# A change to a kernel

A Trainium2 kernel in Tile. Each change is traced through the code before it is run; then its result is given, and at the end why.

## The inputs

From the reference program:

~~~python
D_MODEL = 1024
BATCH = 1
SEQ = 2048
DEPTH = 1
DEC_BATCH = 8
DEC_SEQ = 8
PAST_LEN = 16384
PAGE_SIZE = 128
MIX_WIDTH = D_MODEL
SGU_WIDTH = MIX_WIDTH // 2
SGU_GROUPS = 8
SGU_GROUP_DIM = SGU_WIDTH // SGU_GROUPS
SGU_CHUNK = 128
RET_WIDTH = MIX_WIDTH - SGU_WIDTH
RET_HEADS = 4
RET_DK = RET_WIDTH // RET_HEADS
RET_DV = RET_WIDTH // RET_HEADS
RET_CHUNK = 128
ROPE_THETA = 10000.0
PLE_DIM = 256
RMS_EPS = 1e-6
LN_EPS = 1e-5
IN_WIDTH = 3 * SGU_WIDTH + RET_HEADS * (2 * RET_DK + 2 * RET_DV)
kernel_name = "hybrid_sgu_retention_decode_step"
_drawn_inputs = setup_inputs
def setup_inputs(seed: int = 0) -> dict:
    key = jax.random.key(seed)
    ks = jax.random.split(key, 16)
    f32 = jnp.float32
    nrm = lambda k, shape, s: jax.random.normal(k, shape, f32) * s
    return {
        "x_prompt": nrm(ks[0], (BATCH, SEQ, D_MODEL), 1.0),
        "x_sample": nrm(ks[1], (DEC_BATCH, DEC_SEQ, D_MODEL), 1.0),
        "state_ret": nrm(ks[2], (DEPTH, DEC_BATCH, RET_HEADS, RET_DK, RET_DV), 0.5),
        "p_prompt": nrm(ks[3], (DEPTH, BATCH, SEQ, PLE_DIM), 1.0),
        "p_sample": nrm(ks[4], (DEPTH, DEC_BATCH, DEC_SEQ, PLE_DIM), 1.0),
        "w_in": nrm(ks[5], (DEPTH, D_MODEL, IN_WIDTH), D_MODEL ** -0.5),
        "w_out": nrm(ks[6], (DEPTH, MIX_WIDTH, D_MODEL), MIX_WIDTH ** -0.5),
        "norm_pre": 1.0 + nrm(ks[7], (DEPTH, D_MODEL), 0.05),
        "norm_post": 1.0 + nrm(ks[8], (DEPTH, D_MODEL), 0.05),
        "sgu_w": nrm(ks[9], (DEPTH, SGU_GROUPS, SGU_CHUNK, SGU_CHUNK), SGU_CHUNK ** -0.5),
        "sgu_b": 1.0 + nrm(ks[10], (DEPTH, SGU_GROUPS, SGU_CHUNK), 0.1),
        "sgu_ln": 1.0 + nrm(ks[11], (DEPTH, SGU_WIDTH), 0.05),
        "ret_gn": 1.0 + nrm(ks[12], (DEPTH, RET_HEADS * RET_DV), 0.05),
        "w_ple_proj": nrm(ks[13], (DEPTH, PLE_DIM, D_MODEL), PLE_DIM ** -0.5),
        "w_ple_gate": nrm(ks[14], (DEPTH, D_MODEL, D_MODEL), D_MODEL ** -0.5),
    }
def setup_inputs(seed=0):
    import zlib
    import numpy as np
    out = dict(_drawn_inputs(seed))
    spreads = {}
    factors = {}
    for name, (base, spread) in spreads.items():
        noise = np.random.default_rng([zlib.crc32(name.encode()), seed]).standard_normal(out[name].shape)
        drawn = base * np.exp(spread * noise) if base else spread * noise
        out[name] = __import__('jax').numpy.asarray(drawn.astype(out[name].dtype))
    for name, factor in factors.items():
        out[name] = (out[name] * factor).astype(out[name].dtype)
    return out
~~~

## The kernel

This version passes the check below. Parts that the changes do not touch are left out, as marked.

~~~python
import heapq
import math
from contextlib import ExitStack
import numpy as np
import concourse.bacc as bacc
import concourse.bass as bass
import concourse.tile as tile
from concourse import bass_utils, mybir
from concourse._compat import with_exitstack
F32 = mybir.dt.float32
F32R = mybir.dt.float32r
BF16 = mybir.dt.bfloat16
# ... lines 13 to 15 left out
P = 128
D = 1024
KD = 8
NT = 16
TS = 64
SB = 8
SL = 8
PAST = 16384
HEADS = 4
DK = 128
G = 8
# ... lines 27 to 30 left out
SAMPLE = NT
GAMMA = [1.0 - 2.0 ** (-5.0 - h) for h in range(HEADS)]
PH_T = 104
PH_S = 114
PH_U = 74
PH_O = 138
LAG_L = 14
LAG_O = 30
LAG_D = 12
LAG_W = 14
WARM = 36
# ... lines 42 to 47 stand in the diff
        self.count = 0
        self.live = []
        self.seq = 0
        self.events = []
    def at(self, count, fn):
        self.seq += 1
        heapq.heappush(self.events, (count, self.seq, fn))
    def later(self, lag, fn):
        self.at(self.count + lag, fn)
    def start(self, gen, lag=0):
        self.seq += 1
        item = [self.count + lag, self.seq, gen]
        self.live.append(item)
        return item
# ... lines 62 to 79 left out
        while item in self.live:
# ... lines 81 to 85 left out
def hybrid_step(ctx: ExitStack, tc: tile.TileContext, a: dict):
    nc = tc.nc
    V, S, GP, PE, SY = nc.vector, nc.scalar, nc.gpsimd, nc.tensor, nc.sync
    const = ctx.enter_context(tc.tile_pool(name="const", bufs=1))
    ring = ctx.enter_context(tc.tile_pool(name="ring", bufs=SLOTS))
    work = ctx.enter_context(tc.tile_pool(name="work", bufs=2))
    ps_main = ctx.enter_context(tc.tile_pool(name="ps_main", bufs=4, space=bass.MemoryType.PSUM))
    ps_side = ctx.enter_context(tc.tile_pool(name="ps_side", bufs=4, space=bass.MemoryType.PSUM))
    dram = ctx.enter_context(tc.tile_pool(name="dram", bufs=1, space=bass.MemoryType.DRAM))
    uid = [0]
    def name(s):
        uid[0] += 1
        return f"{s}_{uid[0]}"
    def slot(label, shape, dt=F32):
        return ring.tile(shape, dt, tag="slot", name=name(label))
    def wtile(shape, dt=F32):
        return slot("W", shape, dt)
    def xhalves(shape, dt=F32, label="X"):
        return [slot(label, shape, dt) for _ in range(2)]
    def t2k(shape, dt=F32):
        return slot("t2", shape, dt)
    def t1k(shape, dt=F32):
        return slot("t1", shape, dt)
    def block_rows(n):
        return work.tile([P, D], F32, tag="bt", name=name("bt"), bufs=2)[0:n]
    def tiny(w):
        return work.tile([P, w], F32, tag="tiny", name=name("ti"), bufs=16)
    def zbank():
        return ps_main.tile([P, 512], F32, tag="z", name=name("z"))
# ... lines 115 to 123 stand in the diff
    factors = const.tile([P, 3], F32, name="factors")
    for i, v in enumerate((0.5, math.sqrt(GELU_A), GELU_C)):
        GP.memset(factors[:, i : i + 1], v)
    nhalf = const.tile([P, 2], F32, name="nhalf")
    GP.memset(nhalf, -0.5)
    zero = const.tile([P, P], BF16, name="zero")
    GP.memset(zero, 0.0)
    warm = const.tile([P, 1], F32, name="warm")
# ... lines 132 to 137 stand in the diff
    def store(dst, src, q=None):
        st.later(LAG_D, lambda: (q or SY).dma_start(out=dst, in_=src))
    def blocks(tile_, src, n):
        parts = src if isinstance(src, list) else [src]
        out = tile_.rearrange("p (b k r) -> p b k r", b=4, r=32)
        by_k, k = out.rearrange("p b k r -> p k b r"), 0
        for part in parts:
            nk = part.shape[1] // P
            V.transpose(out=by_k[:, k : k + nk], in_=part.rearrange("p (k b r) -> p k b r", b=4, r=32))
            k += nk
        return out
    def scatter(dst, src, n, qu=None):
        def go(q):
            (qu or SY).dma_start(
# ... lines 152 to 156 left out
        st.pe = True
        PE.matmul(out, lhsT=l, rhs=r, start=start, stop=stop, skip_group_check=again)
    def weight_pass(specs):
        table, steps = {}, []
        for spec in specs:
            cell = []
            def load(spec=spec, cell=cell):
                raw = wtile([P, 512])
                SY.dma_start(out=raw, in_=spec[2])
                cell.append(raw)
            def high(spec=spec, cell=cell):
                raw, sc = cell[0], spec[3]
                hi = wtile([P, 512], F32R)
                if sc is None:
                    S.copy(out=hi, in_=raw)
                else:
                    S.activation(out=hi, in_=raw, func=AF.Copy, scale=sc)
                cell.append(hi)
            def low(spec=spec, cell=cell):
                (raw, hi), sc = cell, spec[3]
                lo = wtile([P, 512], F32R)
                if sc is None:
                    V.tensor_tensor(out=lo, in0=raw, in1=f(hi), op=ALU.subtract)
                else:
                    V.scalar_tensor_tensor(out=lo, in0=raw, scalar=sc, in1=f(hi), op0=ALU.mult, op1=ALU.subtract)
                table[spec[0], spec[1]] = (hi, lo)
                cell.clear()
            steps.append((load, high, low))
        return table, steps
    def fill(steps, counts):
        for (load, high, low), c in zip(steps, counts):
            st.at(c - LAG_W, load)
            st.at(c, high)
            st.at(c + 3, low)
    def in_specs(groups):
        return [(g, k, a["w_in"][g, k], npre[:, k : k + 1]) for g in groups for k in range(KD)]
    def split_cols(raw, t, eng):
        out = []
        for h in range(2):
            r = raw[h]
            if t == SAMPLE:
                cat = slot("A", [P, 4, P], F32R)
                hi, lo, ops = cat[:, :, 0:TS], cat[:, :, TS:P], (cat,)
            else:
                hi, lo = ops = slot("A", [P, 4, P], F32R), slot("A", [P, 4, P], F32R)
            if len(r.shape) == 4:
                hi, lo = (o.rearrange("p k (a r) -> p a k r", r=32) for o in (hi, lo))
# ... lines 204 to 208 left out
    def load_xT(t):
        src = a["xsT"] if t == SAMPLE else a["xT"][t]
        raw = xhalves([P, 4, np_(t)])
        for h in range(2):
            SY.dma_start(out=raw[h], in_=src[:, 4 * h : 4 * h + 4, :])
        return raw
    def load_tok(t):
        src = a["xs"] if t == SAMPLE else a["x"][t]
        raw = xhalves([P, 512])
# ... lines 218 to 220 left out
    def main_mms(t, ops, table, g, ks, bank):
# ... lines 222 to 224 left out
        for i, k in enumerate(ks):
            first, last = i == 0, i == n - 1
# ... lines 227 to 234 left out
    def result_of(t, bank):
        yield 1
        if t != SAMPLE:
            return bank
        c = t2k([TS, 512])
        S.copy(out=c, in_=bank[TS:P, :])
        yield 3
        V.tensor_tensor(out=c, in0=bank[0:TS, :], in1=c, op=ALU.add)
        yield 3
        return c
    def rms_scale(out, ssq, n, scale):
        GP.tensor_scalar(out=out, in0=ssq, scalar1=scale, scalar2=RMS_EPS, op0=ALU.mult, op1=ALU.add)
        GP.tensor_tensor(out=out, in0=out, in1=nhalf[0:n, 0:1], op=ALU.pow)
    sgu = {}
    def sgu_weights():
        raw = xhalves([P, 4, P])
# ... lines 251 to 262 left out
        lnw = work.tile([P, 512], F32, tag="lc", name="lnw", bufs=1)
        SY.dma_start(out=lnw, in_=a["sgu_ln"])
        sgu["ln"] = lnw
    def sgu_weights_sample():
        raw = t2k([TS, G, TS])
        SY.dma_start(out=raw, in_=a["sguT_s"])
        yield 16
        V.tensor_tensor(out=raw, in0=raw, in1=mask_s.unsqueeze(1).broadcast_to([TS, G, TS]), op=ALU.mult)
# ... lines 271 to 274 left out
        S.activation(out=g, in_=src, func=AF.Square, scale=rsall[0:n, t, 4:5])
        yield 4
        V.scalar_tensor_tensor(out=g, in0=g, scalar=1.0, in1=src, op0=ALU.add, op1=ALU.mult)
        yield 4
        S.activation(out=g, in_=g, func=AF.Tanh, scale=rsall[0:n, t, 5:6])
        yield 4
        V.scalar_tensor_tensor(out=g, in0=g, scalar=1.0, in1=src, op0=ALU.add, op1=ALU.mult)
# ... lines 282 to 284 left out
    def s_post(t, part, bank):
        n = np_(t)
        src = yield from result_of(t, bank)
        rsh, s2 = rsall[0:n, t, 3:4], rsall[0:n, t, 2:3]
# ... lines 289 to 346 left out
    def sgu_batch(b):
        whi, wlo = sgu["w"]
        vh, vl = sbatch.pop(("v", b))
        us = [sbatch.pop(("u", 2 * b + j)) for j in range(2)]
# ... lines 351 to 375 left out
    def sgu_sample(uu):
# ... lines 377 to 388 left out
        scatter(mixT[SAMPLE][:, :, 0:4, :], blocks(t2k([TS, 512]), uu, TS), TS)
    def rms_of_x(t, tok):
        n = np_(t)
# ... lines 392 to 396 left out
        acc = tiny(1)[0:n]
        GP.tensor_tensor(out=acc, in0=acc2[:, 0:1], in1=acc2[:, 1:2], op=ALU.add)
        GP.tensor_scalar(out=acc, in0=acc, scalar1=1.0 / D, scalar2=RMS_EPS, op0=ALU.mult, op1=ALU.add)
        GP.tensor_tensor(out=r, in0=acc, in1=nhalf[0:n, 0:1], op=ALU.pow)
        GP.tensor_tensor(out=rsall[0:n, t, 3:6], in0=factors[0:n], in1=r.broadcast_to([n, 3]), op=ALU.mult)
# ... lines 402 to 412 stand in the diff
        t1, t2 = t2k([P, 4, 2, 64])[0:n], t2k([P, 4, 2, 64])[0:n]
        cosb = cs[0:n, 0:64].unsqueeze(1).broadcast_to([n, 8, 64])
        sinb = cs[0:n, 64:128].unsqueeze(1).broadcast_to([n, 8, 64])
        V.scalar_tensor_tensor(out=t1.rearrange("p x y c -> p (x y) c"), in0=v8, scalar=rs, in1=cosb, op0=ALU.mult, op1=ALU.mult)
        V.scalar_tensor_tensor(out=t2.rearrange("p x y c -> p (x y) c"), in0=v8, scalar=rs, in1=sinb, op0=ALU.mult, op1=ALU.mult)
        yield 6
        qk = t2k([P, 4, 2, 64])[0:n]
        GP.tensor_tensor(out=qk[:, :, 0, :], in0=t1[:, :, 0, :], in1=t2[:, :, 1, :], op=ALU.subtract)
        GP.tensor_tensor(out=qk[:, :, 1, :], in0=t1[:, :, 1, :], in1=t2[:, :, 0, :], op=ALU.add)
        qk = qk.rearrange("p x y c -> p x (y c)")
# ... lines 423 to 428 stand in the diff
        scatter(qkT, bt, n)
        yield max(0, base + PH_T - LAG_L - st.count)
        raw = t2k([P, n // 32, 4, 32])
        SY.dma_start(out=raw, in_=qkT.rearrange("a p k r -> p a k r"))
        yield LAG_L
# ... lines 434 to 443 stand in the diff
        g = t1k([P, 256])[0:n]
# ... lines 445 to 459 stand in the diff
            yield 0
        yield 1
        s = t1k([P, 2, n])[0:n]
        V.tensor_tensor(out=s, in0=ps, in1=msk, op=ALU.mult)
        ret["S", t] = s
    def r_norm(t, pr, ps, g):
        n = np_(t)
        smp = t == SAMPLE
# ... lines 468 to 477 left out
        GP.tensor_tensor(out=fc, in0=mv[:, :, 1], in1=epsd[smp][:, hs], op=ALU.add)
        GP.tensor_tensor(out=fc, in0=fc, in1=nhalf[0:n], op=ALU.pow)
        GP.tensor_scalar(out=fc, in0=fc, scalar1=rsall[0:n, t, 3:4], scalar2=None, op0=ALU.mult)
        yield 6
        o = t1k([P, 2, P])[0:n]
        for h in range(2):
            V.tensor_scalar(
                out=o[:, h, :], in0=ps[:, h, :], scalar1=mv[:, h, 0:1], scalar2=fc[:, h : h + 1],
                op0=ALU.subtract, op1=ALU.mult,
            )
        yield 3
        GP.tensor_tensor(out=o, in0=o, in1=g.rearrange("p (h e) -> p h e", h=2), op=ALU.mult)
        yield 4
# ... lines 491 to 496 stand in the diff
        for h in range(2):
# ... lines 498 to 503 stand in the diff
            S.copy(out=new, in_=pu)
        else:
            for h in range(2):
                V.scalar_tensor_tensor(
                    out=new[:, h, :], in0=old[:, h, :], scalar=GAMMA[2 * pr + h] ** P, in1=pu[:, h, :],
                    op0=ALU.mult, op1=ALU.add,
                )
        if t == NT - 1:
            yield 2
            for h in range(2):
                S.mul(out=new[:, h, :], in_=new[:, h, :], mul=GAMMA[2 * pr + h] ** -P)
            store(a["o_stp"][:, 2 * pr : 2 * pr + 2, :], new)
        else:
            ret["st"] = new
# ... lines 518 to 524 stand in the diff
            if t > 0:
                mm(po[:, h, :], T[:, h, :], old[:, h, :], True, False)
                yield 0
            mm(po[:, h, :], s[:, h, :], v[:, h, :], t == 0, True)
            yield 0
        yield from r_norm(t, pr, po, g)
    def r_sample_state(pr):
        ret["maskq"] = wtile([P, SB, TS])
        SY.dma_start(out=ret["maskq"], in_=a["maskq"])
        for h in range(2):
            sts, split = [], []
            for q in range(2):
                s = wtile([P, 4, P])
                SY.dma_start(out=s, in_=a["state"][2 * pr + h, q])
                yield 20
                S.mul(out=s, in_=s, mul=GAMMA[2 * pr + h] ** SL)
                sts.append(s)
                for j in range(2):
                    c = wtile([P, 2, 2, P], F32R)
                    i = s[:, 2 * j : 2 * j + 2, :]
                    S.copy(out=c[:, :, 0, :], in_=i)
                    yield 3
                    V.tensor_tensor(out=c[:, :, 1, :], in0=i, in1=f(c[:, :, 0, :]), op=ALU.subtract)
                    split.append(c)
            yield 4
            ret["sst", h] = (sts, split)
    def masked_queries(qs):
        out = []
        for q in range(2):
            z = wtile([P, 4, 2, TS], F32R)
            for i in range(2):
                GP.tensor_tensor(
                    out=z[:, :, i, :],
                    in0=f(qs[:, i, :]).unsqueeze(1).broadcast_to([P, 4, TS]),
                    in1=ret["maskq"][:, 4 * q : 4 * q + 4, :],
                    op=ALU.mult,
                )
            out.append(z)
# ... lines 563 to 568 stand in the diff
        for h in range(2):
            qs = wtile([P, 2, TS], F32R)
            S.copy(out=qs[:, 0, :], in_=T[:, h, :])
            yield 2
            V.tensor_tensor(out=qs[:, 1, :], in0=T[:, h, :], in1=f(qs[:, 0, :]), op=ALU.subtract)
            zs.append((yield from masked_queries(qs)))
        yield LAG_O
        s = ret.pop(("S", t))
        po = sbank().rearrange("p (h s e) -> p h s e", h=2, s=2)
        for h in range(2):
            split = ret["sst", h][1]
            for b in range(SB):
                z = zs[h][b // 4][:, b % 4].rearrange("p s r -> p (s r)")
                mm(po[:, h], z, split[b // 2][:, b % 2], b == 0, b == SB - 1)
# ... lines 583 to 588 left out
        S.copy(out=o, in_=po[TS:P])
        yield 3
        V.tensor_tensor(out=o, in0=po[0:TS], in1=o, op=ALU.add)
        V.tensor_tensor(out=o[:, :, 0, :], in0=o[:, :, 0, :], in1=o[:, :, 1, :], op=ALU.add)
# ... lines 593 to 595 left out
        S.copy(out=kc[0:TS], in_=k)
        S.copy(out=vc[0:TS, 0:2, :], in_=v)
        S.copy(out=vc[TS:P, 0:2, :], in_=v)
        yield 6
        V.tensor_tensor(out=kc[TS:P], in0=k, in1=f(kc[0:TS]), op=ALU.subtract)
        V.tensor_tensor(out=vc[0:TS, 2:4, :], in0=v, in1=f(vc[0:TS, 0:2, :]), op=ALU.subtract)
# ... lines 602 to 611 left out
        todo = [(h, q) for h in range(2) for q in range(2)]
# ... lines 613 to 618 left out
        for h, q in todo:
# ... lines 620 to 625 left out
            sts = ret["sst", h][0][q]
            flat = sts.rearrange("p b e -> p (b e)")
            V.tensor_tensor(out=flat, in0=pu, in1=flat, op=ALU.add)
            store(a["o_sts"][2 * pr + h, q], sts)
            yield 10
    PRODUCTS = {
        "m1": ("A11", "B11", "a"), "m5": ("S1", "T1", "c"), "u2": ("S2", "T2", "a"), "c12": ("S4", "B22", "c"),
# ... lines 633 to 638 stand in the diff
            raw = slot("wraw", [P, 512])
            SY.dma_start(out=raw, in_=src(c, 4 * r + k))
            raws[r, c, k] = raw
        def scaled(r, c, k):
            sc = scale and scale(4 * r + k)
            if sc is not None:
                S.mul(out=raws[r, c, k], in_=raws[r, c, k], mul=sc)
        def job(key, k, raw, needs=(), total=None):
            cell = []
            def high():
                hi = slot("W", [P, 512], F32R)
                S.copy(out=hi, in_=raw())
                cell.append(hi)
            def low():
                lo = slot("W", [P, 512], F32R)
# ... lines 654 to 678 left out
    def fast_fill(jobs, counts):
        for (loads, scales, total, high, low), c in zip(jobs, counts):
            for fn in loads:
                st.at(c - 8 - LAG_W, fn)
            for fn in scales:
                st.at(c - 9, fn)
            if total:
                st.at(c - 7, total)
            st.at(c, high)
            st.at(c + 4, low)
    class Fast:
        first = False
        order = ORDER
        def __init__(self, tiles, tab, source, post, begin, aside, more):
            self.tiles, self.tab, self.source, self.post_, self.begin_ = tiles, tab, source, post, begin
            self.aside, self.more = aside, more
            self.sample = tiles[0] == SAMPLE
            self.raw, self.ops = {}, {}
            self.length = (32 if self.sample else 84) + sum(len(c) for c in aside)
        def load(self):
            for i, h in ((0, 0), (0, 1)) if self.sample else ((0, 0), (1, 0), (1, 1), (0, 1)):
                t = self.tiles[i]
                raw = slot("X", [P, np_(t) // 32, 4, 32])
                SY.dma_start(out=raw, in_=self.source[t].rearrange("a p k r -> p a k r")[:, :, 4 * h : 4 * h + 4, :])
                self.raw[i, h] = raw
        def split(self, key, raw):
            if self.sample:
                cat = slot("A", [P, 4, P], F32R)
# ... lines 707 to 713 stand in the diff
            self.ops[key] = ops
        def total(self, x, y, op):
            out = slot("sum", [P, 4, 4, 32])
            GP.tensor_tensor(out=out, in0=x, in1=y, op=op)
            return out
        def prep(self):
            r = self.raw
            if self.sample:
                yield from self.split("A11", r[0, 0])
                yield 8
                yield from self.split("A12", r[0, 1])
                yield from self.more(self.tiles)
                return
            tot = {}
            sums = {
                "S1": lambda: self.total(r[1, 0], r[1, 1], ALU.add),
                "S2": lambda: self.total(tot["S1"], r[0, 0], ALU.subtract),
                "S4": lambda: self.total(r[0, 1], tot["S2"], ALU.subtract),
                "S3": lambda: self.total(r[0, 0], r[1, 0], ALU.subtract),
            }
            raw = {"A11": r[0, 0], "A22": r[1, 1], "A12": r[0, 1]}
            keys = [PRODUCTS[p][0] for p in self.order]
            todo = [x for x in keys if x in sums]
            for i, x in enumerate(keys):
                if todo:
                    y = todo.pop(0)
                    tot[y] = sums[y]()
                yield from self.split(x, tot[x] if x in tot else raw[x])
                yield 8
            yield from self.more(self.tiles)
        def begin(self):
# ... lines 745 to 752 left out
        def main_pair(self):
            banks, seq, fresh = {}, [], set()
            for i, p in enumerate(self.order):
# ... lines 756 to 758 left out
                for k in range(4):
                    for j in range(3):
                        def go(x=x, y=y, b=b, k=k, j=j, new=new):
# ... lines 762 to 765 left out
                            hi, lo = self.ops[x]
                            wh, wl = self.tab[y, k]
                            mm(banks[b], (hi, hi, lo)[j][:, k, :], (wh, wl, wh)[j], start and new, stop, not new)
                        seq.append((go, None))
# ... lines 770 to 773 left out
        def after(self, p, banks):
            t0, t1 = self.tiles
            c = self.parts = getattr(self, "parts", {})
            yield 1
            def copy(key, b):
                c[key] = slot("C", [P, 512])
                S.copy(out=c[key], in_=banks[b])
# ... lines 781 to 786 stand in the diff
                copy("m5", "c")
            elif p == "u2":
                copy("u2", "a")
            elif p == "c12":
                add("u2", "c", t0, 1)
# ... lines 792 to 801 stand in the diff
            def after(i):
                yield 1
                if i in (1,):
                    return
                b = banks[(0, None, 1, 0)[i]]
                o = slot("C", [TS, 512])
                S.copy(out=o, in_=b[TS:P, :])
                yield 3
                V.tensor_tensor(out=o, in0=b[0:TS, :], in1=o, op=ALU.add)
                if i == 0:
                    c["m1"] = o
                    return
                yield 3
                if i == 2:
                    V.tensor_tensor(out=o, in0=o, in1=c["m1"], op=ALU.add)
                    yield 3
                yield from self.post_(SAMPLE, 1 if i == 2 else 0, o)
            for i, (x, y, b) in enumerate(plan):
                for k in range(4):
                    for j in range(2):
                        def go(i=i, x=x, y=y, b=b, k=k, j=j):
                            self.need(x)
                            first, last = i < 2 and k == 0 and j == 0, k == 3 and j == 1
                            if first:
                                banks[b] = zbank()
                            mm(banks[b], self.ops[x][0][:, k, :], self.tab[y, k][j], first, last, i >= 2)
                        seq.append((go, None))
                seq[-1] = (seq[-1][0], lambda i=i: st.start(after(i)))
# ... lines 830 to 835 stand in the diff
        n = np_(t)
        if part == 0:
            c1["acc", t] = tiny(2)[0:n]
        acc = c1["acc", t]
        c1[part, t] = src
        junk = t2k([P, 512])[0:n]
        S.activation(out=junk, in_=src, func=AF.Square, accum_out=acc[:, part : part + 1])
        if part == 0:
# ... lines 844 to 846 left out
        GP.tensor_tensor(out=r, in0=acc[:, 0:1], in1=acc[:, 1:2], op=ALU.add)
# ... lines 848 to 862 left out
    def c2_begin(tiles):
        def load():
            for t in tiles:
                for g in (1, 0):
                    tl = slot("x2", [P, 512])[0 : np_(t)]
                    SY.dma_start(out=tl, in_=x2d[t][:, 512 * g : 512 * g + 512])
                    c2["x2", t, g] = tl
        st.later(40 if 15 in tiles else 68, load)
    def c2_operands(tiles):
        raws = []
# ... lines 873 to 877 left out
        for t, raw in zip(tiles, raws):
            z = slot("A", [P, 2, 2, P], F32R)
            if t == SAMPLE:
                hi, lo, ops = z[:, 0, :, 0:TS], z[:, 0, :, TS:P], (z[:, 0],)
            else:
                hi, lo = ops = z[:, 0], z[:, 1]
# ... lines 884 to 890 left out
        S.activation(out=th, in_=th, func=AF.Tanh, scale=0.5)
# ... lines 892 to 906 left out
    def ple_products(t, g):
        seq, bank = [], [None]
        for k in range(2):
            for j in range(2 if t == SAMPLE else 3):
                def go(k=k, j=j):
                    ops = c2["p", t]
# ... lines 913 to 920 left out
    class Unit:
        def __init__(self, kind, tiles, tables, pr=None):
            self.kind, self.tiles, self.tab, self.pr = kind, tiles, tables, pr
            self.raw, self.ops = {}, {}
            self.first = False
            full = tiles[0] != SAMPLE
            self.length = {"S": 72 if full else 48, "R": 48 if full else 32, "C": 48 if full else 32}[kind] * len(tiles)
        def load(self):
            for t in self.tiles:
                if self.kind == "C":
                    self.raw[t] = xhalves([P, np_(t) // 32, 4, 32])
                    for h in range(2):
                        src = mixT[t].rearrange("a p k r -> p a k r")[:, :, 4 * h : 4 * h + 4, :]
                        SY.dma_start(out=self.raw[t][h], in_=src)
# ... lines 935 to 942 stand in the diff
                else:
                    self.raw["tok", t] = load_tok(t)
        def prep(self):
            for t in self.tiles:
                self.ops[t] = yield from split_cols(self.raw.pop(t), t, GP if self.kind == "S" else V)
                if self.kind == "S":
                    yield 2
                    yield from rms_of_x(t, self.raw["tok", t])
                    if t == SAMPLE:
                        st.start(sgu_weights_sample())
        def begin(self):
            if self.kind == "C":
                t = self.tiles[0]
                def load():
                    c1["tok", t] = load_tok(t)
                st.later(20, load)
        def main(self):
            kind, seq = self.kind, []
            def group(t, ops, g, ks, post, new_bank=zbank):
                bank = [None]
                mms = main_mms(t, ops, self.tab, g, ks, bank)
                first = mms[0]
                def begin():
# ... lines 966 to 984 left out
            elif kind == "C":
                t = self.tiles[0]
                for g in range(2):
                    seq += group(t, opsof(t), g, range(KD), lambda b, g=g: c1_post(t, g, b))
            else:
                t, pr = self.tiles[0], self.pr
                seq += group(t, opsof(t), 3 + 2 * pr, range(KD), lambda b: r_qk(t, pr, b))
                seq += group(t, opsof(t), 4 + 2 * pr, range(KD), lambda b: r_vg(t, pr, b))
            return seq
    class _Lazy:
        def __init__(self, d, k):
            self.d, self.k = d, k
        def __getitem__(self, i):
            return self.d[self.k] if i == 0 else None
    order = list(range(8)) + [SAMPLE] + list(range(8, NT))
    pairs = [[2 * j, 2 * j + 1] for j in range(NT // 2)]
    tabS, fillS = weight_pass(in_specs([1, 0, 2]))
# ... lines 1002 to 1019 stand in the diff
        if tiles[0] == SAMPLE:
            before = [(SAMPLE, 1), (SAMPLE, 0)]
        else:
            t0, t1 = tiles
            before = [(t0, 1), (t1, 1), (t1, 0), (t0, 0)]
        if j == 8:
# ... lines 1026 to 1032 stand in the diff
        c += u.length
    with tc.manual_schedule(engines={ENG.PE, ENG.SP, ENG.Activation, ENG.DVE, ENG.Pool}):
        idle = sbank()
        for _ in range(WARM):
            PE.matmul(idle[:, 0:P], lhsT=zero, rhs=zero, start=True, stop=True)
        u0 = units[0]
        for t in u0.tiles:
            u0.ops[t] = [(slot("A", [P, 4, P], F32R), slot("A", [P, 4, P], F32R)) for _ in range(2)]
        def x_part(t, q):
            s = slice(2 * q, 2 * q + 2)
            raw = t1k([P, 2, P])
            SY.dma_start(out=raw, in_=a["xT"][t, :, s, :])
            hi, lo = u0.ops[t][q // 2]
# ... lines 1046 to 1048 left out
        for q in range(4):
            for j in range(2):
                load, high, low = fillS[2 * q + j]
# ... lines 1052 to 1057 left out
            x_part(u0.tiles[2], q)
# ... lines 1059 to 1061 left out
        for j in range(16):
            st.at(F_A * j + F_0, fillS[8 + j][0])
            st.at(F_A * j + F_B + F_0, fillS[8 + j][1])
            st.at(F_A * j + F_B + F_0 + 3, fillS[8 + j][2])
        for j in range(3):
            st.at(24 + 14 * j, lambda j=j: first_rms(j))
        st.at(66, sgu_norm)
        for j, key in enumerate(list(specs)[1:]):
# ... lines 1070 to 1098 stand in the diff
            elif i == 2:
                lead = begin[u] - 202, begin[u] - begin[units[1]]
            else:
                lead = begin[u] - begin[units[i - 2]], begin[u] - begin[units[i - 1]]
            st.at(begin[u] - lead[0], u.load)
            st.at(begin[u] - lead[1], lambda u=u: start_prep(u))
        for i, u in enumerate(units):
            assert st.count == begin[u]
            if isinstance(u, Unit) and i:
                st.finish(u.prepping)
            u.begin()
# ... lines 1110 to 1115 left out
def host_layout(x_prompt, x_sample, state_ret, p_prompt, p_sample, w_in, w_out, norm_pre, norm_post,
                sgu_w, sgu_b, sgu_ln, ret_gn, w_ple_proj, w_ple_gate):
    c = np.ascontiguousarray
    A = lambda v: np.asarray(v)
    x = A(x_prompt)[0].reshape(NT, P, D)
    xs = A(x_sample).reshape(TS, D)
    arr = {}
    arr["x"] = c(x)
    arr["xs"] = c(xs)
    arr["xT"] = c(x.reshape(NT, P, KD, P).transpose(0, 3, 2, 1))
    arr["xsT"] = c(xs.reshape(TS, KD, P).transpose(2, 1, 0))
    w = A(w_in)[0]
    groups = [w[:, 0:512], w[:, 512:1024], w[:, 1024:1536]]
    for pr in range(2):
        q0, k0, v0, g0 = (1536 + 512 * i + 256 * pr for i in range(4))
        groups.append(np.concatenate([w[:, q0 : q0 + 256], w[:, k0 : k0 + 256]], axis=1))
        groups.append(np.concatenate([w[:, v0 : v0 + 256], w[:, g0 : g0 + 256]], axis=1))
    arr["w_in"] = c(np.stack([g.reshape(KD, P, 512) for g in groups]))
    cols2 = lambda m: c(A(m)[0].reshape(-1, P, 2, 512).transpose(2, 0, 1, 3))
# ... lines 1135 to 1141 stand in the diff
    sb = A(sgu_b)[0]
    arr["sbias"] = c(sb.T)
    arr["sbias_s"] = c(np.tile(sb[:, :SL].T, (SB, 1)))
    s0 = A(state_ret)[0]
    arr["state"] = c(s0.reshape(2, 4, HEADS, DK, DK).transpose(2, 0, 3, 1, 4))
    arr["pT"] = c(A(p_prompt)[0, 0].reshape(NT, P, 2, P).transpose(0, 3, 2, 1))
    arr["psT"] = c(A(p_sample)[0].reshape(TS, 2, P).transpose(2, 1, 0))
    return arr
def constants():
    arr = {}
    ex = -np.arange(64, dtype=np.float32) / np.float32(64)
    inv = (10000.0 ** ex.astype(np.float64)).astype(np.float32)
    cs = np.zeros((NT + 1, P, P), np.float32)
# ... lines 1155 to 1161 left out
    tril = (j[:, None] <= j[None, :]).astype(np.float32)
# ... lines 1163 to 1165 left out
    same = s[:, None] // SL == s[None, :] // SL
# ... lines 1167 to 1169 left out
    cols = np.zeros((P, 16), np.float64)
# ... lines 1171 to 1203 left out
~~~

## The check

Each version is built for the chip and then run in the instruction-level simulator with its race detector on. The run must end, and the outputs must be finite and agree with the reference within bounds. A version can fail by a data race, a semaphore race, a deadlock, NaN or inf, wrong values, a read of memory that it has not written, or a refusal by the build. The simulator fills memory that was never written with NaN and refuses most reads of bytes that still belong to an earlier tile. Tile gives a tile its slot at its first write; tiles of one tag take their slots in the order in which the code first writes them, while other ready work may be reordered; a deadlock over slots is found when the kernel is built.

## Change 1, to the kernel above

~~~diff
--- before.py
+++ after.py
@@ -42,6 +42,7 @@
 F_A = 7
 F_B = 20
 F_0 = 10
+F_U = 22
 SLOTS = 101
 class Stream:
     def __init__(self):
@@ -115,9 +116,9 @@
     def sbank():
         return ps_side.tile([P, 512], F32, tag="s", name=name("s"))
     f = lambda ap: ap.bitcast(F32)
-    specs = dict(npre=[P, KD], mask=[P, HEADS, P], tril=[P, P], cols=[P, 16], sbias=[P, G], sbias_s=[TS, G], mask_s=[TS, TS], maskb=[P, SB])
+    specs = dict(npre=[P, KD], mask=[P, HEADS, P], tril=[P, P], cols=[P, 16], sbias=[P, G], retgn=[P, 4], sbias_s=[TS, G], mask_s=[TS, TS], maskb=[P, SB])
     cst = {k: const.tile(s, F32, name="c_" + k) for k, s in specs.items()}
-    npre, mask, tril, cols, sbias, sbias_s, mask_s, maskb = (cst[k] for k in specs)
+    npre, mask, tril, cols, sbias, retgn, sbias_s, mask_s, maskb = (cst[k] for k in specs)
     wk = {False: cols[:, 0:4], True: cols[0:TS, 4:8]}
     epsd = {False: cols[:, 8:12], True: cols[0:TS, 12:16]}
     rsall = const.tile([P, NT + 1, 6], F32, name="rsall")
@@ -132,6 +133,9 @@
     S.activation(out=warm, in_=nhalf[:, 0:1], func=AF.Tanh)
     mixT = [dram.tile([4 if t < NT else 2, P, KD, 32], F32, name=f"mixT{t}") for t in range(NT + 1)]
     x2T = [dram.tile([4 if t < NT else 2, P, KD, 32], F32, name=f"x2T{t}") for t in range(NT + 1)]
+    xsum = [
+        {k: [dram.tile([P, 4, P], F32, name=f"x{k}{j}{i}") for i in "hl"] for k in ("S1", "S2", "S3", "S4")} for j in range(NT // 2)
+    ]
     x2d = [dram.tile([P if t < NT else TS, D], F32, name=f"x2d{t}") for t in range(NT + 1)]
     st = Stream()
     np_ = lambda t: TS if t == SAMPLE else P
@@ -402,11 +406,11 @@
         GP.tensor_scalar(out=rsall[0:n, t, 1:2], in0=acc, scalar1=4.0 * LN_EPS, scalar2=None, op0=ALU.mult)
         GP.tensor_tensor(out=rsall[0:n, t, 2:3], in0=rsall[0:n, t, 3:4], in1=rsall[0:n, t, 3:4], op=ALU.mult)
     ret = {}
-    def r_qk(t, pr, bank):
+    def r_qk(t, pr, bank, done=False):
         base = st.count - 24
         n = np_(t)
         smp = t == SAMPLE
-        src = (yield from result_of(t, bank))[0:n]
+        src = (bank if done else (yield from result_of(t, bank)))[0:n]
         rs = rsall[0:n, t, 0:1]
         cs = ret.pop(("cs", t))
         v8 = src.rearrange("p (x c) -> p x c", c=64)
@@ -423,6 +427,7 @@
         w = wk[smp][:, 2 * pr : 2 * pr + 2].unsqueeze(2).broadcast_to([n, 2, P])
         GP.tensor_tensor(out=qk[:, 2:4, :], in0=qk[:, 2:4, :], in1=w, op=ALU.mult)
         ret["k", t] = qk
+        ret["at", t] = st.count
         yield 10
         bt = blocks(t2k([P, 512])[0:n], qk.rearrange("p x c -> p (x c)"), n)
         qkT = dram.tile([n // 32, P, 4, 32], F32, tag=f"qkT{n}", name=name("qkT"), bufs=4)
@@ -434,10 +439,10 @@
         T = t2k([P, 4, n])
         S.copy(out=T.rearrange("p k (a r) -> p a k r", r=32), in_=raw)
         ret["T", t] = (T, st.count + 3)
-    def r_vg(t, pr, bank):
+    def r_vg(t, pr, bank, done=False):
         n = np_(t)
         base = st.count - 48
-        src = (yield from result_of(t, bank))[0:n]
+        src = (bank if done else (yield from result_of(t, bank)))[0:n]
         rs, rsh = rsall[0:n, t, 0:1], rsall[0:n, t, 3:4]
         v = t1k([P, 2, P])[0:n]
         S.activation(out=v.rearrange("p h e -> p (h e)"), in_=src[:, 0:256], func=AF.Copy, scale=rs)
@@ -445,15 +450,16 @@
         S.activation(out=g, in_=src[:, 256:512], func=AF.Tanh, scale=rsh)
         yield 4
         V.scalar_tensor_tensor(out=g, in0=g, scalar=1.0, in1=src[:, 256:512], op0=ALU.add, op1=ALU.mult)
-        yield 2
-        GP.tensor_tensor(out=g, in0=g, in1=ret["gn"][0:n, 256 * pr : 256 * pr + 256], op=ALU.mult)
         yield max(0, base + PH_U - st.count)
+        while ("k", t) not in ret or st.count < ret["at", t] + F_U:
+            yield 2
         yield from (r_sample if t == SAMPLE else r_tile)(t, pr, v, g)
     def r_scores(t, msk):
         n = np_(t)
         while ("T", t) not in ret or st.count < ret["T", t][1]:
             yield 2
         T = ret["T", t][0]
+        ret["scored"] = st.count
         ps = sbank()[0:n, 0 : 2 * n].rearrange("p (h c) -> p h c", h=2)
         for h in range(2):
             mm(ps[:, h, :], T[:, 2 + h, :], T[:, h, :], True, True)
@@ -491,6 +497,8 @@
         bt = blocks(t1k([P, 256])[0:n], o.rearrange("p h e -> p (h e)"), n)
         scatter(mixT[t][:, :, 4 + 2 * pr : 6 + 2 * pr, :], bt, n)
     def r_tile(t, pr, v, g):
+        while ret.get(("turn", pr), 0) != t:
+            yield 2
         base = st.count - PH_U
         qk = ret.pop(("k", t))
         pu = sbank()[:, 0:256].rearrange("p (h e) -> p h e", h=2)
@@ -498,6 +506,7 @@
             mm(pu[:, h, :], qk[:, 2 + h, :], v[:, h, :], True, True)
             yield 0
         yield 1
+        ret["turn", pr] = t + 1
         old = ret.pop("st", None)
         new = t1k([P, 2, P])
         if t == 0:
@@ -518,7 +527,7 @@
         yield max(0, base + PH_S - st.count)
         yield from r_scores(t, mask[:, 2 * pr : 2 * pr + 2, :])
         T = ret.pop(("T", t))[0]
-        yield max(0, base + PH_O - st.count)
+        yield max(0, max(base + PH_O, ret["scored"] + 22) - st.count)
         s = ret.pop(("S", t))
         po = sbank()[:, 0:256].rearrange("p (h e) -> p h e", h=2)
         for h in range(2):
@@ -563,6 +572,7 @@
             yield 4
         return out
     def r_sample(t, pr, v, g):
+        yield max(0, ret["sample", pr] - st.count)
         yield from r_scores(t, mask_s.unsqueeze(1).broadcast_to([TS, 2, TS]))
         T, qk = ret.pop(("T", t))[0], ret.pop(("k", t))
         zs = []
@@ -633,6 +643,7 @@
         "u3": ("S3", "T3", "a"), "c21": ("A22", "T4", "d"), "c11": ("A12", "B21", "b"),
     }
     ORDER = ("m1", "m5", "u2", "c12", "u3", "c21", "c11")
+    RETENTION = ("m1", "m5", "c11", "u2", "c12", "c21", "u3")
     def fast_weights(src, scale=None):
         table, raws, jobs = {}, {}, []
         def load(r, c, k):
@@ -707,7 +718,8 @@
                 hi, lo, ops = cat[:, :, 0:TS], cat[:, :, TS:P], (cat,)
             else:
                 hi, lo = ops = slot("A", [P, 4, P], F32R), slot("A", [P, 4, P], F32R)
-            hi, lo = (o.rearrange("p k (a r) -> p a k r", r=32) for o in (hi, lo))
+            if raw.shape[1] != 4 or len(raw.shape) == 4:
+                hi, lo = (o.rearrange("p k (a r) -> p a k r", r=32) for o in (hi, lo))
             S.copy(out=hi, in_=raw)
             yield 4
             V.tensor_tensor(out=lo, in0=raw, in1=f(hi), op=ALU.subtract)
@@ -781,6 +793,7 @@
             def add(key, b, t, part):
                 V.tensor_tensor(out=c[key], in0=banks[b], in1=c[key], op=ALU.add)
                 st.start(self.post_(t, part, c[key]), 1)
+            late = self.order.index("c21") < self.order.index("u3")
             if p == "m1":
                 copy("m1", "a")
             elif p == "m5":
@@ -792,10 +805,12 @@
             elif p == "u3":
                 copy("u3", "a")
                 add("m5", "a", t1, 1)
-            elif p == "c21":
+                if late:
+                    add("u3", "d", t1, 0)
+            elif p == "c11":
+                add("m1", "b", t0, 0)
+            elif not late:
                 add("u3", "d", t1, 0)
-            else:
-                add("m1", "b", t0, 0)
         def main_sample(self):
             banks, seq, c = {}, [], {}
             plan = (("A11", "B11", 0), ("A11", "T1", 1), ("A12", "B22", 1), ("A12", "B21", 0))
@@ -830,6 +845,72 @@
                 if i < len(self.aside):
                     seq += self.aside[i]
             return seq
+    def spill_sums(j):
+        t0, t1 = 2 * j, 2 * j + 1
+        r0, r1 = load_xT(t0), load_xT(t1)
+        yield 20
+        s2 = slot("sum", [P, 4, P])
+        todo = [
+            ("S1", r1[1], lambda: GP.tensor_tensor(out=r1[1], in0=r1[0], in1=r1[1], op=ALU.add)),
+            ("S2", s2, lambda: GP.tensor_tensor(out=s2, in0=r1[1], in1=r0[0], op=ALU.subtract)),
+            ("S4", r0[1], lambda: GP.tensor_tensor(out=r0[1], in0=r0[1], in1=s2, op=ALU.subtract)),
+            ("S3", r0[0], lambda: GP.tensor_tensor(out=r0[0], in0=r0[0], in1=r1[0], op=ALU.subtract)),
+        ]
+        for key, raw, total in todo:
+            total()
+            yield 10
+            hi, lo = slot("A", [P, 4, P], F32R), slot("A", [P, 4, P], F32R)
+            S.copy(out=hi, in_=raw)
+            yield 6
+            V.tensor_tensor(out=lo, in0=raw, in1=f(hi), op=ALU.subtract)
+            for o, d in zip((hi, lo), xsum[j][key]):
+                store(d, f(o))
+            yield 20
+    class FastR(Fast):
+        def __init__(self, tiles, tab, pr, order):
+            self.pr, self.order = pr, order
+            Fast.__init__(self, tiles, tab, None, self.finished, None, [], None)
+        def finished(self, t, part, src):
+            return (r_vg, r_qk)[part](t, self.pr, src, True)
+        def load(self):
+            for t in self.tiles:
+                cs = work.tile([P, P], F32, tag="cs", name=name("cs"), bufs=3)
+                SY.dma_start(out=cs[0 : np_(t)], in_=a["cs"][t, 0 : np_(t)])
+                ret["cs", t] = cs
+        def prep(self):
+            if self.sample:
+                raw = load_xT(SAMPLE)
+                yield 24
+                for h in range(2):
+                    yield from self.split(("A11", "A12")[h], raw[h])
+                    yield 4
+                return
+            raws = {}
+            half = {"A11": (0, 0), "A12": (0, 1), "A22": (1, 1)}
+            keys = [PRODUCTS[p][0] for p in self.order]
+            def fetch(x):
+                if x in half:
+                    i, h = half[x]
+                    raws[x] = slot("X", [P, 4, P])
+                    SY.dma_start(out=raws[x], in_=a["xT"][self.tiles[i]][:, 4 * h : 4 * h + 4, :])
+                else:
+                    ops = slot("A", [P, 4, P], F32R), slot("A", [P, 4, P], F32R)
+                    for o, d in zip(ops, xsum[self.tiles[0] // 2][x]):
+                        SY.dma_start(out=f(o), in_=d)
+                    self.ops[x] = ops
+            fetch(keys[0])
+            yield 12
+            fetch(keys[1])
+            yield 6
+            for i, x in enumerate(keys):
+                if i + 2 < len(keys):
+                    fetch(keys[i + 2])
+                yield 4
+                if x in half:
+                    yield from self.split(x, raws[x])
+                    yield 4
+                else:
+                    yield 8
     c1 = {}
     def c1_post(t, part, bank):
         src = (yield from result_of(t, bank))[0 : np_(t)]
@@ -935,8 +1016,6 @@
                     continue
                 self.raw[t] = load_xT(t)
                 if self.kind == "R":
-                    if t == SAMPLE:
-                        st.start(r_sample_state(self.pr))
                     cs = work.tile([P, P], F32, tag="cs", name=name("cs"), bufs=3)
                     SY.dma_start(out=cs[0 : np_(t)], in_=a["cs"][t, 0 : np_(t)])
                     ret["cs", t] = cs
@@ -1002,18 +1081,16 @@
     class Remap:
         def __getitem__(self, gk):
             return tabS[[1, 0, 2][gk[0]], gk[1]]
-    tabR, stepsR = [], []
-    for pr in range(2):
-        tb, fl = weight_pass(in_specs([3 + 2 * pr, 4 + 2 * pr]))
-        tabR.append(tb)
-        stepsR.append(fl)
-    tabC1, stepsC1 = weight_pass([(g, k, a["w_out"][g, k], None) for g in range(2) for k in range(KD)])
+    tabR0, stepsR0 = weight_pass(in_specs([3, 4]))
+    tabR1, jobsR1 = fast_weights(lambda c, k: a["w_in"][6 - c, k], lambda k: npre[:, k : k + 1])
+    tabC1, stepsC1 = weight_pass([(g, k, a["w_out"][g, k], retgn[:, k - 4 : k - 3] if k > 3 else None) for g in range(2) for k in range(KD)])
     tabC2, jobsC2 = fast_weights(lambda c, k: a["w_gate"][c, k])
     tabP, stepsP = weight_pass([(g, k, a["w_ple"][g, k], None) for g in range(2) for k in range(2)])
     unitsS = [Unit("S", [0, 1, 2], Remap())] + [Unit("S", [t], Remap()) for t in order[3:]]
     unitsS[0].first = True
-    unitsR = [[Unit("R", [t], tabR[pr], pr) for t in order] for pr in range(2)]
-    unitsC1 = [Unit("C", [t], tabC1) for t in order]
+    unitsR0 = [Unit("R", [t], tabR0, 0) for t in order]
+    unitsR1 = [FastR(p, tabR1, 1, RETENTION if j else ORDER) for j, p in enumerate(pairs)] + [FastR([SAMPLE], tabR1, 1, ORDER)]
+    unitsC1 = [Unit("C", [t], tabC1) for t in list(range(NT)) + [SAMPLE]]
     unitsC2, before = [], []
     for j, tiles in enumerate(pairs[:4] + [[SAMPLE]] + pairs[4:]):
         aside = [ple_products(*tg) for tg in before]
@@ -1026,7 +1103,7 @@
             own = [ple_products(*tg) for tg in before]
             aside = (aside + [[]] * 4)[0:4] + [own[0], own[1] + own[2] + own[3]]
         unitsC2.append(Fast(tiles, tabC2, x2T, c2_post, c2_begin, aside, c2_operands))
-    units = unitsS + unitsR[0] + unitsR[1] + unitsC1 + unitsC2
+    units = unitsS + unitsR0 + unitsR1 + unitsC1 + unitsC2
     begin, c = {}, 0
     for u in units:
         begin[u] = c
@@ -1070,29 +1147,32 @@
             st.at(90 + 5 * j, lambda key=key: SY.dma_start(out=cst[key], in_=a[key]))
         st.start(sgu_weights(), 150)
         first8 = lambda u2: [begin[u2] + 12 * j for j in range(8)]
-        fill(stepsR[0], [begin[unitsS[-1]] + 8 + 4 * j for j in range(8)] + [begin[unitsS[-1]] + 40 + 5 * j for j in range(8)])
-        us = unitsR[0]
-        fill(stepsR[1], first8(us[-3]) + [begin[us[-1]] + 6 + 6 * j for j in range(8)])
-        us = unitsR[1]
-        fill(stepsC1, first8(us[-3]) + [begin[us[-1]] + 6 + 6 * j for j in range(8)])
+        fill(stepsR0, [begin[unitsS[-1]] + 8 + 4 * j for j in range(8)] + [begin[unitsS[-1]] + 40 + 5 * j for j in range(8)])
+        for j in range(NT // 2):
+            st.start(spill_sums(j), 350 + 190 * j)
+        last = begin[unitsR0[-1]]
+        fast_fill(jobsR1, [last - 22 * (14 - j) for j in range(14)] + [last + 8 + 8 * j for j in range(14)])
+        last = begin[unitsR1[-2]]
+        fill(stepsC1, [last + 50 + 5 * j for j in range(16)])
+        for pr, u in ((0, unitsR0[8]), (1, unitsC1[4])):
+            ret["sample", pr] = begin[u] + (PH_U if pr == 0 else 0)
+            st.start(r_sample_state(pr), begin[u] - 96)
         last = begin[unitsC1[-1]]
         fast_fill(jobsC2, [last - 20 * (18 - j) for j in range(18)] + [last + 8 + 9 * j for j in range(10)])
         fill(stepsP, [last + 90 + 10 * j for j in range(4)])
-        def ret_gn():
-            ret["gn"] = work.tile([P, 512], F32, tag="lc", name="gnw", bufs=1)
-            SY.dma_start(out=ret["gn"], in_=a["ret_gn"])
         def c1_norm():
             ret["npost"] = xhalves([P, 512], label="npost")
             for h in range(2):
                 SY.dma_start(out=ret["npost"][h], in_=a["npost"][:, 512 * h : 512 * h + 512])
-        st.at(begin[unitsR[0][0]], ret_gn)
         st.at(begin[unitsC1[0]] + 20, c1_norm)
         def start_prep(u):
             u.prepping = st.start(u.prep())
         for i, u in enumerate(units):
             if i == 0:
                 continue
-            if isinstance(u, Fast):
+            if isinstance(u, FastR):
+                lead = 48, 46
+            elif isinstance(u, Fast):
                 lead = 92, 54
             elif i == 1:
                 lead = begin[u] - 118, begin[u] - 136
@@ -1135,7 +1215,8 @@
     arr["w_out"], arr["w_gate"], arr["w_ple"] = cols2(w_out), cols2(w_ple_gate), cols2(w_ple_proj)
     arr["npre"] = c(A(norm_pre)[0].reshape(KD, P).T)
     rep = lambda v: c(np.tile(A(v)[0][None], (P, 1)))
-    arr["npost"], arr["sgu_ln"], arr["ret_gn"] = rep(norm_post), rep(sgu_ln), rep(ret_gn)
+    arr["npost"], arr["sgu_ln"] = rep(norm_post), rep(sgu_ln)
+    arr["retgn"] = c(A(ret_gn)[0].reshape(HEADS, P).T)
     sw = A(sgu_w)[0]
     arr["sguT"] = c(sw.transpose(2, 0, 1))
     arr["sguT_s"] = c(np.tile(sw[:, :SL, :SL].transpose(2, 0, 1), (SB, 1, SB)))
~~~

### Trace

1. The hunks in order.
 - `F_U = 22`.
 - The constant `retgn=[P, 4]` joins `specs`.
 - `xsum` adds DRAM tiles `[P, 4, P]`: 8 pairs, 4 sums, hi and lo.
 - `r_qk` and `r_vg` gain `done`. `ret["at", t]` and `ret["scored"]` are new waits, and the gain multiply on `g` goes.
 - `r_tile` gains a `turn` wait, and `r_sample` waits for `ret["sample", pr]`.
 - The product order `RETENTION` appears; `Fast.split` accepts flat `raw`; `after` is reordered through `late`.
 - `spill_sums` and `FastR` are new.
 - The state load leaves `Unit.load`.
 - The tables become `tabR0`, `tabR1` and a scaled `tabC1`; C1 now runs 0..15, then SAMPLE.
 - The fills, leads and host array `retgn` follow.

2. Gain folding. Is the removed multiply replaced on the right axis? The mix columns of pair `pr` go to `mixT` blocks `4 + 2 * pr` and on, so block k>3 is head k-4. `retgn[:, k - 4 : k - 3]` is a [P,1] column, and the host builds `reshape(HEADS, P).T`, so partition e of column h is gain h*128+e. That is the row scale `w_out` needs. `high` passes it as an ACT scale and `low` as a pointer scalar, both in SBUF, as `npre` is passed. The load loop `st.at(90 + 5 * j, ...)` covers every key after `npre`, so `retgn` arrives at count 110, long before C1's weights. Later constants move by 5; `maskb` arrives at 125.

3. Weight columns of pair 1. `a["w_in"][6 - c, k]` gives c=0 group 6 (v,g) and c=1 group 5 (q,k). `(r_vg, r_qk)[part]` sends part 0 to `r_vg` and part 1 to `r_qk`, which matches. The jobs number 7 matrices by 4 k = 28, and the counts are 14+14. How a job lists its scales is left out (lines 654 to 678).

4. The sums in `spill_sums`. `r1[1] = r1[0] + r1[1]` is S1; `s2 = S1 - r0[0]` is S2; `r0[1] - s2` is S4; `r0[0] - r1[0]` is S3. In-place S1 destroys A22, which no later sum here uses, and S3 comes last, after S2 has read `r0[0]`. These equal the lambdas of `Fast.prep`. The engines are GpSimd on SBUF, then ACT, then DVE; no PSUM is involved.

5. Is `xsum` written before the first fetch? S units take 16*72+48=1200 counts and R0 takes 16*48+32=800, so pair 0 begins at 2000 and pair j at 2000+84j. Spill j starts at 350+190j and lasts about 20+4*36=164 plus `LAG_D`. Spill 7 starts at 1680 and ends near 1856. The first fetch is at 2000-46=1954. Every store is therefore emitted before its load, and the tile framework orders the DRAM dependency.

6. Element types: `store(d, f(o))` and `SY.dma_start(out=f(o), in_=d)` are F32 to F32, so HWDGE makes no cast. That matters because the DMA page of the Trainium skill allows casts only from GpSimd. The stored bits came from F32R writes, so the values stay rounded. Whether a builder check objects to an F32R matmul operand filled through an F32 view is not stated by the Trainium skill.

7. `split`. Full FastR raw `[P,4,128]`: the condition `raw.shape[1] != 4 or len(raw.shape) == 4` is false, so hi and raw agree flat. FastR sample `[P,4,64]`: false, hi is `cat[:, :, 0:64]`, which agrees. C2 raw `[P,4,4,32]` takes the rearrange by length, and C2 sample `[P,2,4,32]` by 2 != 4.

8. `after` under `RETENTION`. m1 copies bank a. m5 copies c. c11 hits `elif p == "c11"` and adds m1 to b, giving A11B11+A12B21. u2 copies a, now m1+S2T2. c12 adds c to u2. c21 falls through since `late` is true. u3 copies a, adds a to m5 for t1 part 1, then adds d to u3 for t1 part 0. Under `ORDER`, c21 reaches `elif not late` after u3 was copied. Each copy precedes its in-place add, and every product lands once. The start and stop flags stand in lines left out.

9. Retention state. In pair 1, `r_vg` of t0 starts before `r_qk` of t0. It loops on `("k", t)`, which `r_tile` popped in pair 0, so no stale key is accepted; `ret["at", t]` is rewritten with it. The turn wait: t=0 passes through `get(..., 0)`, t=1 waits until `turn` becomes 1, and t=15 needs 16-1. After `ret["turn", pr] = t + 1` no yield stands before `ret["st"] = new`, so t+1 cannot pop an absent state. Could pair 1's t=0 pop pair 0's last state? Pair 0's t=15 runs near 1952+74=2026, while pair 1's `r_qk` for t=0 starts near 2050 and `F_U` follows. The state is already consumed. `ret["scored"]` is shared by tiles, but a foreign value only lengthens a wait.

10. Sample state. For pair 1 `r_sample_state` starts at C1[4]-96 and lasts about 2*56=112, ending near +16. `r_sample` starts at +0, spends yields on masked queries and `LAG_O` = 30 before `ret["sst", h]`. C1's SAMPLE unit loads `mixT[SAMPLE]` at C1[14], 480 counts after C1[4], so the scatter has been emitted. Unit t=15 loads at C1[13], also late enough.

11. The `cs` tag has `bufs=3`, yet `FastR.load` writes two per pair at begin-48, count +36 of the previous pair j. Can the SP queue block for ever? The second write needs the slot of t0 of pair j, released by `r_qk`'s DVE reads. Under `RETENTION` c12 ends at 60, the add is at 61 and `r_qk` at 62. SP is stalled from 36 to 62. ACT may stall behind it: the `T` copy of the preceding t0, whose raw load falls at about 44, comes at 58, and pair j+1's A11 copy comes at 38+22=60.

12. Does DVE at 62 hang on those? The add at 61 reads `c["u2"]`, copied at about 49, and bank c from products whose operands were fetched before 36: keys[6] is fetched near +20 to +28. The next split's DVE subtract comes at 64, after 62. Scores that need the stalled `T` come after 61, behind c12 on PE. So DVE frees the slot and SP resumes. For pair 0 (`ORDER`) the release is near 50. The sample's load writes one `cs` only, into a slot read near begin+2. No cycle appears, though the margin is two counts.

13. Ring of 101 slots: the total of live slots cannot be formed, since several generators are left out. PSUM: each bank that pair 1 takes is drained by ACT or DVE work emitted before it is needed again. `Fast.begin` receives `begin_` = None in FastR; its body is in lines left out, so nothing can be concluded.

14. Weighing. Algebra, keys, write-before-read order and operand legality hold in the printed lines. The riskiest new access is the second `cs` write per pair on SP, closed by `r_qk`'s immediate read when `done` is true, at 62, ahead of the split's subtract at 64. Remaining doubt is a deadlock over `cs` or ring slots, then a build refusal. The forecast is a pass.

Verdict before the run: it passes the check (chance of passing: 70 in 100).

### Result

The version deadlocked.

~~~text
DeadlockException: Deadlock detected!
Tile cs_1222_5804 (needed by I-5805, InstDMACopy from kernel.py::878) is waiting for a slot of tag 'cs' of pool 'work' (bufs=3); all of that tag's slots are held by cs_1145_5517, cs_1146_5519, cs_1221_5802.
If the tiles on a line above must be live at the same time, raise bufs= for their tag or give some of them another tag.
  line 1273, in kernel: with tile.TileContext(nc) as tc:
~~~

## Trying a fix

The message says that `cs_1222_5804` finds all three `cs` slots held. `FastR.load` writes two tiles 48 counts before each pair, at +36 of the running pair. So `cs_1145_5517` and `cs_1146_5519` are likely the running pair's, and `cs_1221_5802` the next pair's first. Under `RETENTION`, `c12` ends at +60 and `r_qk` reads the first tile at +62. In between, `prep` at +38 emits `fetch(keys[0])`, whose ring slot is first written on the blocked SP queue. Slots of one tag are first written in code order, so `copy("u2", "a")` at +49 waits behind it, and the add and `r_qk` with it: a cycle. The second `cs` write must follow +62. Delaying it costs no memory, unlike a fourth buffer. `Unit.load` and the sample write one tile each and fit.

~~~diff
--- before.py
+++ after.py
@@ -874,8 +874,11 @@
             return (r_vg, r_qk)[part](t, self.pr, src, True)
         def load(self):
-            for t in self.tiles:
+            def fetch_cs(t):
                 cs = work.tile([P, P], F32, tag="cs", name=name("cs"), bufs=3)
                 SY.dma_start(out=cs[0 : np_(t)], in_=a["cs"][t, 0 : np_(t)])
                 ret["cs", t] = cs
+            fetch_cs(self.tiles[0])
+            for t in self.tiles[1:]:
+                st.later(34, lambda t=t: fetch_cs(t))
         def prep(self):
             if self.sample:
~~~

The second table is now written at begin-14, +70 of the running pair, after the reads at +62 that free a slot. Its own reader comes at +62 under `ORDER` and +86 under `RETENTION`, so the key exists in time. The next first write at +36 finds both older tiles read. No memory is added. The remaining risk is a second deadlock, over the 101 ring slots or the PSUM banks, or a fault in the new waits, which the first one hid. Chance of passing: 68 in 100.

The patched version passed the check.

The run confirms that the second `cs` load, moved 34 counts later, lets the build finish and the check pass; it does not show which pair stopped, and the patched version was not run on a chip. The patch cures the fault for the check. It gives up 34 counts of that load's lead. Two statements are too narrow. The first stopping place need not be "Under `RETENTION`": pair 0 takes `ORDER`. Nor is a write after +62 a must, since four buffers hold the four tiles.

## Why change 1 failed

The rule that decides the case is the stated one that tiles of one tag are first written in code order; here every ring tile has `tag="slot"`.

The tries' chain through the u2 copy does not describe pair 0, which runs `ORDER`. There u2's matmuls end at 36 and its copy is emitted at 37, ahead of the fetch at 38. The add comes at 49 and `r_qk` at 50. Its first read of `cs` writes `t1`, from `t2k`, and that tile waits for the X tile fetched behind the blocked load. This link is enough for a cycle, and it holds for later pairs too.

Before the change each R unit loaded a single `cs`, at the begin of the unit two before it, after the unit three before had read its own, so three slots sufficed.

On a chip. The build stops while the instructions are being ordered, so no program exists and nothing reaches a chip.

The trace in hindsight. Steps 11 and 12 went wrong. Step 11 saw that the second `cs` write blocks SP from +36, but its "SP is stalled from 36 to 62" gave an end to a stall that has none; step 12 then concluded "So DVE frees the slot and SP resumes." Operand arrival and queue order were checked, but not the ring slot that `r_qk`'s DVE instruction needs for its output. Comparing the fetch at 38 with `r_qk` at 50 for pair 0, or 62 later, closes the cycle.

The "two counts" of margin, 62 against 64, therefore measured the wrong thing. Step 13 treated the ring only as a total of live slots, not as an ordering, and step 14 named the right access but called it closed. Step 9's "`r_vg` of t0 starts before `r_qk` of t0" holds only under `RETENTION`: in the first unit, which runs `ORDER`, `r_qk` of tile 0 comes at 50 and its `r_vg` at 86. That slip has no part in this failure.

To carry over. When a change makes a unit load more tiles of a small tag ahead of time, count the live tiles at that load. If they exceed `bufs`, check whether the releasing instruction, or anything that it waits for, needs work behind the blocked load. One such need is a first write to a tile of a shared tag whose earlier tile is loaded on the blocked queue.
